# A change to a kernel

A Trainium2 kernel in raw Bass. Each change is traced through the code before it is run; then its result is given, and at the end why.

## The inputs

From the reference program:

~~~python
D_MODEL = 1024
BATCH = 1
SEQ = 256
DEPTH = 2
N_MIXERS = 2
N_CONV = (DEPTH + 1) // 2
N_NSA = DEPTH // 2
CONV_WIDTH = 31
HEAD_DIM = 64
N_HEADS = D_MODEL // HEAD_DIM
N_KV = 4
GROUP = N_HEADS // N_KV
CMP_BLOCK = 32
CMP_STRIDE = 16
CMP_HIDDEN = 256
SLC_BLOCK = 64
N_SEL = 16
WINDOW = 512
Q_BLOCK = 32
ROPE_THETA = 10000.0
NSA_IN = N_HEADS * HEAD_DIM + 6 * N_KV * HEAD_DIM + 3 * N_HEADS
N_GROUPS = 4
EXPERTS_PER_GROUP = 8
N_EXPERTS = N_GROUPS * EXPERTS_PER_GROUP
EXPERT_TOPK = 2
D_EXPERT = 512
EXPERT_BLOCK = 256
PLE_DIM = 256
EPS = 1e-6
NEG = -1e30
kernel_name = "hybrid_conv_nsa_hmoe_ple"
_drawn_inputs = setup_inputs
def setup_inputs(seed: int = 0) -> dict:
    key = jax.random.key(seed)
    ks = iter(jax.random.split(key, 40))
    D, F = D_MODEL, D_EXPERT
    def nrm(shape, fan_in):
        return jax.random.normal(next(ks), shape, jnp.float32) * (fan_in ** -0.5)
    def gain(shape):
        return 1.0 + 0.02 * jax.random.normal(next(ks), shape, jnp.float32)
    def small(shape, s=0.02):
        return s * jax.random.normal(next(ks), shape, jnp.float32)
    x = jax.random.normal(next(ks), (BATCH, SEQ, D), jnp.float32)
    p = jax.random.normal(next(ks), (DEPTH, BATCH, SEQ, PLE_DIM), jnp.float32)
    offset = jax.random.randint(next(ks), (BATCH, 1), 0, 1024, dtype=jnp.int32)
    positions = (offset + jnp.arange(SEQ, dtype=jnp.int32)[None, :]).astype(jnp.int32)
    return {
        "x": x, "p": p, "positions": positions,
        "g_mix": gain((DEPTH, D)), "g_ffn": gain((DEPTH, D)), "g_ple": gain((DEPTH, D)),
        "conv_w_pw1": nrm((N_CONV, D, 2 * D), D), "conv_b_pw1": small((N_CONV, 2 * D)),
        "conv_w_dw": nrm((N_CONV, CONV_WIDTH, D), CONV_WIDTH), "conv_b_dw": small((N_CONV, D)),
        "conv_ln_g": gain((N_CONV, D)), "conv_ln_b": small((N_CONV, D)),
        "conv_w_pw2": nrm((N_CONV, D, D), D), "conv_b_pw2": small((N_CONV, D)),
        "nsa_w_in": nrm((N_NSA, D, NSA_IN), D),
        "nsa_q_norm": gain((N_NSA, HEAD_DIM)), "nsa_k_norm": gain((N_NSA, 3, HEAD_DIM)),
        "nsa_cmp_pe": small((N_NSA, 2, CMP_BLOCK, HEAD_DIM), 0.1),
        "nsa_cmp_w1": nrm((N_NSA, 2, CMP_BLOCK * HEAD_DIM, CMP_HIDDEN), CMP_BLOCK * HEAD_DIM),
        "nsa_cmp_w2": nrm((N_NSA, 2, CMP_HIDDEN, HEAD_DIM), CMP_HIDDEN),
        "nsa_w_out": nrm((N_NSA, N_HEADS * HEAD_DIM, D), N_HEADS * HEAD_DIM),
        "moe_w_rg": nrm((DEPTH, D, N_GROUPS), D), "moe_b_rg": small((DEPTH, N_GROUPS), 0.01),
        "moe_w_re": nrm((DEPTH, D, N_EXPERTS), D), "moe_b_re": small((DEPTH, N_EXPERTS), 0.01),
        "moe_w_gate": nrm((DEPTH, N_EXPERTS, D, F), D), "moe_w_up": nrm((DEPTH, N_EXPERTS, D, F), D),
        "moe_w_down": nrm((DEPTH, N_EXPERTS, F, D), F),
        "ple_w_proj": nrm((DEPTH, PLE_DIM, D), PLE_DIM), "ple_w_gate": nrm((DEPTH, D, D), D),
    }
def setup_inputs(seed=0):
    import zlib
    import numpy as np
    out = dict(_drawn_inputs(seed))
    spreads = {}
    factors = {'g_ple': 8.0, 'nsa_q_norm': 8.0, 'nsa_k_norm': 8.0, 'moe_b_rg': 2.769, 'moe_b_re': 4.107}
    for name, (base, spread) in spreads.items():
        noise = np.random.default_rng([zlib.crc32(name.encode()), seed]).standard_normal(out[name].shape)
        drawn = base * np.exp(spread * noise) if base else spread * noise
        out[name] = __import__('jax').numpy.asarray(drawn.astype(out[name].dtype))
    for name, factor in factors.items():
        out[name] = (out[name] * factor).astype(out[name].dtype)
    return out
~~~

## The kernel

This version passes the check below. Parts that the changes do not touch are left out, as marked.

~~~python
from contextlib import ExitStack
import numpy as np
import concourse.bass as bass
from concourse import mybir
ALU = mybir.AluOpType
ACT = mybir.ActivationFunctionType
F32 = mybir.dt.float32
I32 = mybir.dt.int32
AX = mybir.AxisListType
P = 128
DEPTH = 2
D = 1024
T = 256
NT = T // P
KD = D // P
TAPS = 31
HEADS, DH, NKV = 16, 64, 4
CMP_STRIDE, CMP_BLOCK, CMP_HID = 16, 32, 256
NC_ = T // CMP_STRIDE - 1
NG, NE, NEG_E = 4, 32, 8
# ... lines 21 to 23 left out
EPS = 1e-6
NEG = -1e30
BIGI = 1000.0
MAGIC = 12582912.0
# ... lines 28 to 35 stand in the diff
BGU, BGX, BHT, BY = 4, 5, 6, 7
H_DVE = [0, 4, 6, 10, 14, 16, 20]
H_ACT = [0, 0, 2, 2, 2, 4, 4]
RS_BEFORE = [0, 2, 4, 6, 9, 11]
ROW_MIX, ROW_FFN, ROW_PLE, ROW_BPW1, ROW_BDW, ROW_LNG, ROW_LNB, NROWS = 0, 16, 32, 48, 64, 72, 80, 88
def build(nc, x, p, positions, g_mix, g_ffn, g_ple, conv_w_pw1, conv_b_pw1, conv_w_dw, conv_b_dw,
# ... lines 42 to 44 left out
    with ExitStack() as ctx:
        def sb(name, shape, dt=F32):
            return ctx.enter_context(nc.sbuf_tensor(name, shape, dt))
        def sem(name):
            return ctx.enter_context(nc.semaphore(name))
        PS = ctx.enter_context(nc.psum_tensor("PS", [P, 8, 512], F32))
# ... lines 51 to 53 left out
        hn = sb("hn", [P, NT, D])
        xnT = sb("xnT", [P, KD, T])
        ppw = sb("ppw", [P, 4096])
        ident = sb("ident", [P, P])
        ones = sb("ones", [P, P])
        upper = sb("upper", [P, P])
        cmask = sb("cmask", [P, 2, P])
        vecT = sb("vecT", [P, NROWS])
        g8 = sb("g8", [P, 2, 8])
        wr = sb("wr", [P, DEPTH, KD, NG + NE])
        rowb = sb("rowb", [1, DEPTH * (NG + NE)])
        rstd = sb("rstd", [P, 2, NT])
        iot = sb("iot", [P, 32])
        ioti = sb("ioti", [P, 32], I32)
        iot256 = sb("iot256", [P, 32])
        iote = sb("iote", [P, 32])
        diot = sb("diot", [P, 32])
        thr = sb("thr", [P, 7])
# ... lines 72 to 85 stand in the diff
        eqr = carve(512).rearrange("p (a t) -> p a t", a=2)
        wT = [carve(256) for _ in range(2)]
# ... lines 88 to 121 left out
        off[0] = 0
# ... lines 123 to 149 left out
        mcol = carve(8)
        Pb2 = carve(1536)
        off[0] = 0
        sgm = [carve(256) for _ in range(2)]
# ... lines 154 to 164 stand in the diff
        wproj = ppw[:, 2048:4096].rearrange("p (c d) -> p c d", c=2)
        pin = ppw[:, 0:512].rearrange("p (t d) -> p t d", t=NT)
# ... lines 167 to 171 left out
        def dense(buf):
            return buf.rearrange("p (k n) -> p k n", k=KD)
        WB = [wb[:, i, :] for i in range(3)]
        R0 = [ring[:, 0, 4096 * i:4096 * (i + 1)] for i in range(3)]
        R1 = [ring[:, 1, 4096 * i:4096 * (i + 1)] for i in range(3)]
        PW1 = [WB[0], WB[1], WB[2], R1[0]]
        PW2 = [R1[1], R1[2]]
        w_last = WB[1].rearrange("p (k f) -> p k f", k=8)
        cv0 = ppw[:, 0:KD * (T + TAPS - 1)].rearrange("p (k q) -> p k q", k=KD)
        cT = hn[:, :, :].rearrange("p t (k q) -> p (t k) q", q=T)
        S = ring[:, 1, :]
# ... lines 183 to 190 left out
        Pc = ppw[:, 3072:4096].rearrange("p (t n e) -> p t n e", t=2, n=16)
        pT = S[:, 3072:6144].rearrange("p (b n) -> p b n", b=2)
        Pb = [x_.rearrange("p (i n) -> p i n", i=2) for x_ in (ppw[:, 0:1536], ppw[:, 1536:3072], Pb2)]
# ... lines 194 to 207 stand in the diff
        gu_in = [sem(f"gu_in{i}") for i in range(2)]
        last_in = sem("last_in")
        dn_in = [sem(f"dn_in{i}") for i in range(2)]
        out_st = sem("out_st")
        c_pool, c_dve, c_act = sem("c_pool"), sem("c_dve"), sem("c_act")
        const_ok = sem("const_ok")
        vtr, vec_ok = sem("vtr"), sem("vec_ok")
        h_dve, h_act = sem("h_dve"), sem("h_act")
        ssq_ok, var_ok, rs_ok, hn_dve, hn_act, tr_ok = sem("ssq_ok"), sem("var_ok"), sem("rs_ok"), sem("hn_dve"), sem("hn_act"), sem("tr_ok")
        xt_dve, xt_act = sem("xt_dve"), sem("xt_act")
        pw1_mm, sig_ok, glu_ok, conv_ok, lnmm, ln_c, ln_sq, ln_r, silu_ok, out_mm = [
            sem(s) for s in ("pw1_mm", "sig_ok", "glu_ok", "conv_ok", "lnmm", "ln_c", "ln_sq",
                             "ln_r", "silu_ok", "out_mm")]
        ptr, pT_ok, pp_mm, pp_ok = sem("ptr"), sem("pT_ok"), sem("pp_mm"), sem("pp_ok")
# ... lines 222 to 250 left out
        def _(sp):
            def cols(w, n):
                return w.rearrange("(k p) n -> p k n", p=P)[:, :, 512 * n:512 * (n + 1)]
            def gate_up_load(L, e, to, g, done):
                sp.dma_start(to, (moe_w_gate, moe_w_up)[g][L, e].rearrange("(p k) f -> p (k f)", k=8)).then_inc(done, 16)
# ... lines 256 to 265 left out
            def experts(L):
# ... lines 267 to 269 left out
                if L == 1:
                    expert(1, NE - 2, 0, NE + NE - 3)
                    sp.wait_ge(gu_mm, NE + NE - 2)
                    gate_up_load(1, NE - 1, R1[1], 1, gu_in[1])
# ... lines 274 to 290 stand in the diff
                    o = P * (c0 % 4)
                    sp.dma_start(dense(PW1[2 * (c0 // 4) + g])[:, :, o:o + P * (c1 - c0)], w).then_inc(pw1_in[i], 16)
            for n in range(2):
                sp.dma_start(dense(PW2[n]), cols(conv_w_pw2[0], n)).then_inc(w2_in[n], 16)
            expert(0, 0, 0)
            sp.wait_ge(pw1_mm, 4)
# ... lines 297 to 308 stand in the diff
            for n, b in ((3, 0), (4, 1), (0, 2)):
                if n == 0:
                    sp.wait_ge(y_mm, NE - 1)
                sp.dma_start(dense(R0[b]), cols(nsa_w_in[0], n)).then_inc(in_in[n], 16)
# ... lines 313 to 315 left out
            sp.dma_start(pei[0:16, :, :], nsa_cmp_pe[0].rearrange("s (j u) e -> j s (u e)", u=2)).then_inc(att_in, 16)
            for m, v in enumerate((nsa_q_norm[0:1, :], nsa_k_norm[0, 1:2, :], nsa_k_norm[0, 2:3, :], nsa_k_norm[0, 0:1, :])):
                sp.dma_start(gn[:, m, :], v.broadcast_to([P, DH])).then_inc(att_in, 16)
            sp.dma_start(invb, inv_freq.broadcast_to([P, DH // 2])).then_inc(att_in, 16)
            for s in range(2):
                sp.dma_start(w2c[:, s, :, :], nsa_cmp_w2[0, s].rearrange("(c p) n -> p c n", p=P)).then_inc(att_in, 16)
            sp.wait_ge(pl_mm, 3)
            sp.dma_start(dense(WB[0]), cols(nsa_w_in[0], 1)).then_inc(in_in[1], 16)
            sp.wait_ge(pl_mm, 4)
            sp.dma_start(WB[1].rearrange("p (j n) -> p j n", j=16),
                         nsa_cmp_w1[0, 0].rearrange("(j p) n -> p j n", p=P)).then_inc(w2_in[0], 16)
# ... lines 327 to 353 left out
        def _(pe):
            def norm_T(a, t):
                pe.wait_ge(hn_act if t else hn_dve, a + 1)
                for k in range(KD):
                    i = pe.transpose(PS[:, 4 + 2 * t + k // 4, (k % 4) * P:(k % 4 + 1) * P],
                                     hn[:, t, k * P:(k + 1) * P], ident[:, :])
                    if k % 4 == 3:
                        i.then_inc(tr_ok, 1)
            def xnT_ready(a, k, t):
                pe.wait_ge(xt_dve if k < 4 else xt_act, 2 * a + t + 1)
            def tokens_out(w, bank, t, done, a=None, lhs=xnT, start=True):
                for k in range(KD):
                    if a is not None:
                        xnT_ready(a, k, t)
                    i = pe.matmul(PS[:, bank, :], lhs[:, k, t * P:(t + 1) * P], w[:, k, :],
# ... lines 369 to 375 stand in the diff
                i.then_inc(ptr, 1)
# ... lines 377 to 384 stand in the diff
                i.then_inc(pp_mm, 1)
# ... lines 386 to 419 stand in the diff
                        xnT_ready(0, k, 1)
# ... lines 421 to 452 stand in the diff
                    for j in range(4):
                        i = pe.matmul(PS[32 * j:32 * j + 32, BGX, 0:Q4].rearrange("q (p c) -> q p c", c=2), lhs[:, t, :], rows[:, j],
# ... lines 455 to 480 left out
            def scatter(w):
# ... lines 482 to 484 left out
                                      ysb[32 * j:32 * j + 32, :], start=False, stop=False, skip_group_check=True)
# ... lines 486 to 497 stand in the diff
                        xnT_ready(a, k, t)
                        i = pe.matmul(o, xnT[:, k, t * P:(t + 1) * P], wr[:, L, k, :], start=False, stop=(k == KD - 1))
# ... lines 500 to 504 left out
                pe.wait_ge(const_ok, 2)
# ... lines 506 to 515 left out
                def rows(v, bk):
# ... lines 517 to 625 left out
            def q_products(t):
                for n in range(2):
                    pe.wait_ge(in_in[n], 16)
# ... lines 629 to 637 left out
            for s in range(2):
                i = pe.transpose(PS[:, 7, 16 * s:16 * s + 16], pei[0:16, s, :], ident[0:16, 0:16])
# ... lines 640 to 646 stand in the diff
                    i = pe.matmul(PS[0:60, s, 0:256], Bc[:, s, j, :, :].rearrange("p g n -> p (g n)"), w1[:, j, :], start=(j == 0), stop=(j == 15))
# ... lines 648 to 750 left out
            for hp in range(8):
                if hp < 5:
                    scores(hp + 3)
                pv(hp)
# ... lines 755 to 768 stand in the diff
            g = nc.gpsimd
            own = [0]
            def link(i):
                own[0] += 1
                i.then_inc(c_pool, 1)
                pool.wait_ge(c_pool, own[0])
# ... lines 775 to 784 left out
            link(g.iota(ioti[:, :], pattern=[[1, 32]], base=0, channel_multiplier=0))
# ... lines 786 to 792 stand in the diff
            def build_sel(c32, to, count, base, ok):
# ... lines 794 to 799 left out
            def build_wT(cc, to, count, base, ok):
                g.tensor_scalar(eqr, srow, cc, None, ALU.is_equal).then_inc(count, 1)
# ... lines 802 to 805 left out
            def moe(L):
                g0 = (NE + 1) * L
                pool.wait_ge(const_ok, 2)
# ... lines 809 to 852 left out
            link(g.tensor_scalar(iot256[:, :], iot[:, :], 256.0, None, ALU.add))
# ... lines 854 to 876 stand in the diff
            rsqrt(5, rstd[:, 1, 0:1])
# ... lines 878 to 880 left out
            pool.wait_ge(h_dve, H_DVE[3])
            link(g.memset(mka, 0.0))
            link(g.memset(mk1, 1.0))
            for t in range(NT):
# ... lines 885 to 891 stand in the diff
                for s in range(2):
# ... lines 893 to 900 left out
        def _(act):
            own = [0]
            def link(i):
                own[0] += 1
                i.then_inc(c_act, 1)
                act.wait_ge(c_act, own[0])
            def norm_half(a):
                if a == 0:
                    act.wait_ge(x_in, 16 * NT)
                else:
                    act.wait_ge(h_dve, H_DVE[a])
                    if H_ACT[a]:
                        act.wait_ge(h_act, H_ACT[a])
                nc.scalar.activation(hn[:, 1, :], h[:, 1, :], ACT.Square, accum_out=rstd[:, 0, 1:2]).then_inc(ssq_ok, 1)
                act.wait_ge(rs_ok, RS_BEFORE[a] + 2)
                nc.scalar.activation(hn[:, 1, :], h[:, 1, :], ACT.Copy, scale=rstd[:, 1, 1:2]).then_inc(hn_act, 1)
            def xnT_copy(a, row, t):
                act.wait_ge(tr_ok, 4 * a + 2 * t + 2)
                for k in range(4, KD):
# ... lines 920 to 945 stand in the diff
                if c >= 2:
                    act.wait_ge(glu_ok, c - 1)
                nc.scalar.activation(sgm[c % 2], PS[:, c % 4, T:2 * T], ACT.Sigmoid,
# ... lines 949 to 967 stand in the diff
                nc.scalar.copy(pT2, PS[:, 4, :].rearrange("p (c q) -> p c q", c=2)).then_inc(pT_ok, 1)
                def products(n):
# ... lines 970 to 976 stand in the diff
                nc.scalar.activation(sm[:, 4, :], sm[:, 3, :], ACT.Exp).then_inc(rt_e, 1)
                products(1)
# ... lines 979 to 984 left out
                nc.scalar.copy(xg, PS[:, BGX, 0:Q4]).then_inc(xg_ok, 1)
                act.wait_ge(rt_row, 3 * L + 1)
                nc.scalar.copy(wrow, PS[:, 7, :].rearrange("p (a q) -> p a q", a=2)).then_inc(row_act, 1)
# ... lines 988 to 1101 left out
            for hp in range(8):
                if hp >= 1:
                    heads_out(hp - 1)
                for b in (1, 2):
                    act.wait_ge(t_mm, 3 * hp + b + 1)
                    nc.scalar.copy(pT[:, hp % 2, 512 * b:512 * (b + 1)], PS[:, 4 + b, :]).then_inc(pt_act, 1)
# ... lines 1108 to 1112 left out
        def _(dve):
            v = nc.vector
            own = [0]
            def link(i):
                own[0] += 1
                i.then_inc(c_dve, 1)
                dve.wait_ge(c_dve, own[0])
            def bc(ap, dims):
                return ap.broadcast_to(dims)
            def square_sum(a):
# ... lines 1123 to 1129 stand in the diff
                v.tensor_scalar(rstd[:, 1, t:t + 1], rstd[:, 0, t:t + 1], 1.0 / D, EPS, ALU.mult, ALU.add).then_inc(var_ok, 1)
            def scale_half(a):
                dve.wait_ge(rs_ok, RS_BEFORE[a] + 1)
                v.tensor_scalar(hn[:, 0, :], h[:, 0, :], rstd[:, 1, 0:1], None, ALU.mult).then_inc(hn_dve, 1)
            def xnT_copy(a, row, t):
                dve.wait_ge(tr_ok, 4 * a + 2 * t + 1)
                v.tensor_tensor(xnT[:, 0:4, t * P:(t + 1) * P], PS[:, 4 + 2 * t, :].rearrange("p (k q) -> p k q", k=4),
                                bc(vecT[:, row:row + 4].unsqueeze(2), [P, 4, P]), ALU.mult).then_inc(xt_dve, 1)
            def norm(a, row):
                square_sum(a)
                dve.wait_ge(ssq_ok, a + 1)
# ... lines 1141 to 1205 stand in the diff
                link(v.tensor_reduce(mx_, vals, AX.X, ALU.max))
                link(v.tensor_tensor(onehot, vals, bc(mx_.unsqueeze(2), [P, 2, n]), ALU.is_equal))
                link(v.tensor_tensor(onehot, onehot, bc(diot[:, 0:n].unsqueeze(1), [P, 2, n]), ALU.mult))
# ... lines 1209 to 1217 left out
            def hT_copy():
# ... lines 1219 to 1225 stand in the diff
                lg, le = R[:, :, 0:NG], R[:, :, NG:NG + NE]
                first_of(lg, sm[:, 0, :], og, sm[:, 1, :], NG)
# ... lines 1228 to 1232 left out
                v.tensor_tensor(dg, lg, bc(sm[:, 0, :].unsqueeze(2), [P, 2, NG]), ALU.subtract).then_inc(rt_d, 1)
# ... lines 1234 to 1237 left out
                v.tensor_tensor(sm[:, 3, :], sm[:, 6, :], sm[:, 2, :], ALU.subtract).then_inc(rt_d, 1)
# ... lines 1239 to 1312 left out
                for t in range(NT):
                    for n in range(2):
# ... lines 1315 to 1319 left out
                        hs = h[:, t, 512 * n:512 * (n + 1)]
# ... lines 1321 to 1390 left out
            for i_, (t, lo, n) in enumerate(((0, 16, 8), (1, 16, 8), (0, 0, 16), (1, 0, 16))):
# ... lines 1392 to 1399 left out
                x_ = raw[:, t, lo:lo + n, :]
                link(v.tensor_tensor(x_, x_, bc(ssn[:, 24:24 + n].unsqueeze(2), [P, n, 64]), ALU.mult))
                for m, lo2, nn in (((0, 0, 16),) if lo == 0 else ((1, 16, 4), (2, 20, 4))):
                    x_ = raw[:, t, lo2:lo2 + nn, :]
# ... lines 1404 to 1467 left out
            def factors(hp):
# ... lines 1469 to 1481 left out
                for i_ in range(2):
                    for t in range(2 - i_):
                        for s in range(2):
                            n = 4 * i_ + 2 * t + s
                            x_ = Pb[hp % 3][:, i_, 256 * t + 128 * (t + 1) * s:256 * t + 128 * (t + 1) * (s + 1)]
                            i = v.tensor_scalar(x_, x_, fac[:, hp % 2, n:n + 1], None, ALU.mult)
# ... lines 1488 to 1494 stand in the diff
            i.then_inc(sc_d, 1)
# ... lines 1496 to 1498 left out
            v.tensor_tensor(pc3, pc3, bc(cst[:, 0, :].unsqueeze(2), [P, 32, NC_]), ALU.subtract).then_inc(sc_d, 1)
# ... lines 1500 to 1508 left out
            v.tensor_tensor(Pc[:, :, :, 0:NC_], Pc[:, :, :, 0:NC_], bc(mk1.unsqueeze(2), [P, 2, 16, NC_]), ALU.mult).then_inc(sc_p, 1)
            dve.wait_ge(sct_mm, 1)
            v.tensor_copy(PcT[:, 2:4, :], PS[:, 5, :].rearrange("p (k q) -> p k q", k=2)).then_inc(pct_ok, 1)
            for hp in range(8):
# ... lines 1513 to 1516 left out
                    dve.wait_ge(o_mm, hp - 1)
# ... lines 1518 to 1528 stand in the diff
        'nsa_cmp_pe', 'nsa_cmp_w1', 'nsa_cmp_w2', 'nsa_w_out', 'moe_w_rg', 'moe_b_rg', 'moe_w_re', 'moe_b_re',
        'moe_w_gate', 'moe_w_up', 'moe_w_down', 'ple_w_proj', 'ple_w_gate']
# ... lines 1531 to 1546 left out
~~~

## The check

Each version is built for the chip and then run in the instruction-level simulator with its race detector on. The run must end, and the outputs must be finite and agree with the reference within bounds. A version can fail by a data race, a semaphore race, a deadlock, NaN or inf, wrong values, a read of memory that it has not written, or a refusal by the build. The simulator fills memory that was never written with NaN and refuses most reads of bytes that still belong to an earlier tile.

## Change 1, to the kernel above

~~~diff
--- before.py
+++ after.py
@@ -28,8 +28,11 @@
 TWO_PI = (6.28125, 1.9350051879882812e-3, 3.0199159819567e-7)
 PI_LO = 3.1415925
 PW1_PARTS = ((0, 1), (1, 2), (2, 4), (4, 8))
-PE_TAPS, POOL_TAPS = 6, 5
-N_VEC, N_MISC, N_ATT = 9, 8 + 6, 8
+PE_TAPS, STACK = 16, 4
+RUNS = PE_TAPS // STACK
+DVE_TAPS = TAPS - PE_TAPS
+XW = T + STACK * (RUNS - 1)
+N_VEC, N_MISC, N_ATT = 7, 8 + 6, 8
 SCALE = DH ** -0.5
 ROPE_THETA = 10000.0
 ACC = 0
@@ -72,14 +75,15 @@
         extc = sb("extc", [P, 1])
         nhalf = sb("nhalf", [P, 1])
         colp = sb("colp", [P, 1])
+        stk = sb("stk", [P, 32])
         xtot = sb("xtot", [P, 1])
         tab = sb("tab", [P, 2, NE], I32)
-        A = sb("arena", [P, 4424])
+        A = sb("arena", [P, 4400])
         off = [0]
         def carve(n):
             a = off[0]
             off[0] += n
-            assert off[0] <= 4424, off[0]
+            assert off[0] <= 4400, off[0]
             return A[:, a:a + n]
         srow = carve(512).rearrange("p (a t) -> p a t", a=2)
         wrow = carve(512).rearrange("p (a t) -> p a t", a=2)
@@ -154,11 +158,13 @@
         prow = carve(512)
         mu, var = prow[:, 0:256], prow[:, 256:512]
         wdw = carve(8 * TAPS).rearrange("p (c w) -> p c w", c=8)
-        accb = [carve(256) for _ in range(2)]
-        dgb = carve(2 * PE_TAPS * P).rearrange("p (b i q) -> p b i q", b=2, i=PE_TAPS)
-        pac = [ppw[:, 2304:2560], ppw[:, 2560:2816]]
-        ptm = ppw[:, 2816:3072]
-        bpw2 = carve(1024)[0:1, :]
+        accb = carve(256)
+        wst = carve(8 * 4 * RUNS).rearrange("p (q c m) -> p q c m", q=4, c=8)
+        xst = [x_.rearrange("p (q u) -> p q u", q=4) for x_ in (ppw[:, 2304:2304 + 4 * XW], carve(4 * XW))]
+        dgb = [x_.rearrange("p (q m s) -> p q m s", q=4, m=RUNS) for x_ in (ppw[:, 3392:3392 + 512], carve(512))]
+        npv = carve(256)
+        sqb = [carve(256) for _ in range(2)]
+        bpw2 = xnT[0:1, 4:8, :].rearrange("p k q -> p (k q)")
         wdw_rows = ppw[0:TAPS, 3072:4096]
         posi = sb("posi", [P, 4], I32)
         pp = ppw[:, 0:2048].rearrange("p (t d) -> p t d", t=NT)
@@ -194,14 +200,14 @@
         PcT = S[:, 6144:7168].rearrange("p (c q) -> p c q", c=4)
         qT = hn[:, :, :].rearrange("p t (k q) -> p (t k) q", q=T)
         kT = xnT[:, :, :].rearrange("p (s g) q -> p s g q", s=2)
-        x_in, vec_in, misc_in, p_in = sem("x_in"), sem("vec_in"), sem("misc_in"), sem("p_in")
+        x_in, vec_in, misc_in, emb_in = sem("x_in"), sem("vec_in"), sem("misc_in"), sem("emb_in")
         g8_in = sem("g8_in")
         pw1_in = [sem(f"pw1_in{i}") for i in range(4)]
         w2_in = [sem(f"w2_in{i}") for i in range(2)]
         ple_in = [sem(f"ple_in{i}") for i in range(2)]
-        proj_in = sem("proj_in")
-        att_in, gate_in, mask_ok = sem("att_in"), sem("gate_in"), sem("mask_ok")
-        tap_mm, dg_ok, ptap_ok, root_in, root_ok = sem("tap_mm"), sem("dg_ok"), sem("ptap_ok"), sem("root_in"), sem("root_ok")
+        att_in, gate_in = sem("att_in"), sem("gate_in")
+        tap_mm, dg_ok, wdw_in, root_in, root_ok = sem("tap_mm"), sem("dg_ok"), sem("wdw_in"), sem("root_in"), sem("root_ok")
+        xst_act, xst_dve = sem("xst_act"), sem("xst_dve")
         x_bld = sem("x_bld")
         pe_step, pool_step = sem("pe_step"), sem("pool_step")
         in_in = [sem(f"in_in{i}") for i in range(5)]
@@ -274,17 +280,10 @@
                     sp.wait_ge(y_mm, NE + NE - 2)
                     down_load(1, NE - 1, R1[2], dn_in[1])
             def embeddings(L):
-                sp.dma_start(pin, p[L, 0].rearrange("(t q) d -> q t d", q=P)).then_inc(p_in, 16)
-                sp.dma_start(wproj, ple_w_proj[L].rearrange("(c p) d -> p c d", p=P)).then_inc(proj_in, 16)
+                sp.dma_start(pin, p[L, 0].rearrange("(t q) d -> q t d", q=P)).then_inc(emb_in, 16)
+                sp.dma_start(wproj, ple_w_proj[L].rearrange("(c p) d -> p c d", p=P)).then_inc(emb_in, 16)
             for t in range(NT):
                 sp.dma_start(h[:, t, :], x[0, t * P:(t + 1) * P, :]).then_inc(x_in, 16)
-            for r, v in ((ROW_MIX, g_mix), (ROW_FFN, g_ffn), (ROW_PLE, g_ple), (ROW_BPW1, conv_b_pw1),
-                         (ROW_BDW, conv_b_dw), (ROW_LNG, conv_ln_g), (ROW_LNB, conv_ln_b)):
-                rows = v.shape[0] * v.shape[1] // P
-                sp.dma_start(prow[r:r + rows, 0:P], v.rearrange("l (r c) -> (l r) c", c=P)).then_inc(vec_in, 16)
-            sp.dma_start(g8[:, :, :], g_ffn.rearrange("l (p k) -> p l k", k=8)).then_inc(g8_in, 16)
-            sp.dma_start(wdw_rows, conv_w_dw[0]).then_inc(vec_in, 16)
-            sp.dma_start(bpw2, conv_b_pw2).then_inc(vec_in, 16)
             for i, (c0, c1) in enumerate(PW1_PARTS):
                 for g in range(2):
                     w = conv_w_pw1[0].rearrange("(k p) n -> p k n", p=P)[:, :, D * g + P * c0:D * g + P * c1]
@@ -297,12 +296,14 @@
             for n in range(2):
                 sp.dma_start(dense(WB[n]), cols(ple_w_gate[0], n)).then_inc(ple_in[n], 16)
             sp.wait_ge(pw1_mm, 8)
+            sp.dma_start(bpw2, conv_b_pw2).then_inc(w2_in[0], 16)
+            gate_up_load(0, 1, R1[0], 0, gu_in[1])
             sp.dma_start(dense(WB[2]), cols(nsa_w_in[0], 2)).then_inc(in_in[2], 16)
-            gate_up_load(0, 1, R1[0], 0, gu_in[1])
             sp.wait_ge(conv_ok, KD)
             embeddings(0)
+            sp.wait_ge(out_mm, 3)
+            gate_up_load(0, 1, R1[1], 1, gu_in[1])
             sp.wait_ge(out_mm, 4)
-            gate_up_load(0, 1, R1[1], 1, gu_in[1])
             down_load(0, 1, R1[2], dn_in[1])
             experts(0)
             sp.wait_ge(gu_mm, NE - 1)
@@ -369,7 +370,7 @@
                                   start=start and k == 0, stop=(k == KD - 1))
                 i.then_inc(done, 1)
             def embeddings_T(L):
-                pe.wait_ge(p_in, 16 * (L + 1))
+                pe.wait_ge(emb_in, 32 * (L + 1))
                 for c in range(2):
                     for t in range(NT):
                         i = pe.transpose(PS[:, 4, (2 * c + t) * P:(2 * c + t + 1) * P], pin[:, t, c * P:(c + 1) * P], ident[:, :])
@@ -377,8 +378,7 @@
             def embedding_product(L, n, t):
                 if (n, t) == (0, 0):
                     pe.wait_ge(pT_ok, L + 1)
-                    pe.wait_ge(proj_in, 16 * (L + 1))
-                    pe.wait_ge(h_dve, H_DVE[3 * L + 1] - 2)
+                    pe.wait_ge(h_dve, H_DVE[3 * L + 1])
                 for c in range(2):
                     i = pe.matmul(PS[:, 2 * n + t, :], pT2[:, c, t * P:(t + 1) * P],
                                   wproj[:, c, 512 * n:512 * (n + 1)], start=(c == 0), stop=(c == 1))
@@ -386,34 +386,45 @@
             pe.wait_ge(const_ok, 1)
             pe.wait_ge(vec_in, 16 * N_VEC)
             pe.transpose(PS[:, 0, 0:NROWS], prow[0:NROWS, 0:P], ident[0:NROWS, 0:NROWS]).then_inc(vtr, 1)
+            norm_T(0, 0)
+            norm_T(0, 1)
+            pe.wait_ge(wdw_in, 16)
             for c in range(KD):
                 i = pe.transpose(PS[:, 2, c * TAPS:(c + 1) * TAPS], wdw_rows[:, c * P:(c + 1) * P],
                                  ident[0:TAPS, 0:TAPS])
             i.then_inc(vtr, 1)
-            norm_T(0, 0)
-            norm_T(0, 1)
             def taps(c):
-                pe.wait_ge(glu_ok, c + 1)
                 pe.wait_ge(dg_ok, c + 1)
                 if c >= 2:
                     pe.wait_ge(conv_ok, c - 1)
-                for i_ in range(PE_TAPS):
-                    w = TAPS - PE_TAPS + i_
-                    i = pe.matmul(PS[:, 4 + c % 2, 0:T], dgb[:, c % 2, i_, :], cv0[:, c, w:w + T],
-                                  start=(i_ == 0), stop=(i_ == PE_TAPS - 1))
+                pe.wait_ge(xst_act, c + 1)
+                pe.wait_ge(xst_dve, c + 1)
+                for m in range(RUNS):
+                    for q in range(4):
+                        i = pe.matmul(PS[32 * q:32 * q + 32, 4 + c % 2, 0:T], dgb[c % 2][:, q, m, :],
+                                      xst[c % 2][:, q, STACK * m:STACK * m + T], start=(m == 0), stop=(m == RUNS - 1))
                 i.then_inc(tap_mm, 1)
-            def channel_sum(c):
-                pe.wait_ge(conv_ok, c + 1)
+            def pivot_sum():
+                pe.wait_ge(conv_ok, 1)
+                pe.matmul(PS[:, 6, T:2 * T], ones[:, :], cT[:, 0, :], start=True, stop=True).then_inc(lnmm, 1)
+            def channel_sums(c):
+                if c < 2:
+                    pe.wait_ge(ln_c, c + 1)
+                else:
+                    pe.wait_ge(conv_ok, c + 1)
                 i = pe.matmul(PS[:, 6, 0:T], ones[:, :], cT[:, c, :], start=(c == 0), stop=(c == KD - 1))
                 if c == KD - 1:
                     i.then_inc(lnmm, 1)
+                pe.wait_ge(ln_sq, c + 1)
+                i = pe.matmul(PS[:, 7, 0:T], ones[:, :], sqb[c % 2], start=(c == 0), stop=(c == KD - 1))
+                i.then_inc(lnmm, 1)
             for c in range(KD):
                 part = (0, 1, 2, 2, 3, 3, 3, 3)[c]
                 pe.wait_ge(pw1_in[part], 32)
                 if c >= 4:
                     pe.wait_ge(glu_ok, c - 3)
-                else:
-                    pe.wait_ge(vec_ok, 2)
+                elif c >= 1:
+                    pe.wait_ge(vec_ok, 3)
                 for g in range(2):
                     w = dense(PW1[2 * (c // 4) + g])
                     for k in range(KD):
@@ -421,32 +432,33 @@
                         i = pe.matmul(PS[:, c % 4, g * T:(g + 1) * T], w[:, k, (c % 4) * P:(c % 4 + 1) * P],
                                       xnT[:, k, :], start=(k == 0), stop=(k == KD - 1))
                 i.then_inc(pw1_mm, 1)
+                if c == 2:
+                    pivot_sum()
                 if c >= 1:
                     taps(c - 1)
                 if c >= 3:
-                    channel_sum(c - 3)
-            taps(KD - 1)
+                    channel_sums(c - 3)
+            channel_sums(KD - 3)
+            pe.wait_ge(w2_in[0], 32)
             for n in range(2):
                 for t in range(NT):
                     pe.matmul(PS[:, 2 * n + t, :], ones[0:1, :], bpw2[:, 512 * n:512 * (n + 1)], start=True, stop=False)
-            for c in range(KD - 3, KD):
-                channel_sum(c)
-            for c in range(KD):
-                pe.wait_ge(ln_sq, c + 1)
-                i = pe.matmul(PS[:, 7, 0:T], ones[:, :], xnT[:, c, :], start=(c == 0), stop=(c == KD - 1))
-            i.then_inc(lnmm, 1)
-            for n in range(2):
-                pe.wait_ge(w2_in[n], 16)
-                for t in range(NT):
-                    if (n, t) == (1, 1):
+            taps(KD - 1)
+            for c in range(KD - 2, KD):
+                channel_sums(c)
+            pe.wait_ge(w2_in[1], 16)
+            for t in range(NT):
+                for n in range(2):
+                    if (t, n) == (1, 0):
                         embeddings_T(0)
+                    if (t, n) == (1, 1):
+                        pe.wait_ge(pT_ok, 1)
+                        norm_T(1, 0)
                     for k in range(KD):
-                        pe.wait_ge(silu_ok, k + 1)
-                        i = pe.matmul(PS[:, 2 * n + t, :], cT[:, k, t * P:(t + 1) * P], dense(PW2[n])[:, k, :],
+                        pe.wait_ge(silu_ok, KD * t + k + 1)
+                        i = pe.matmul(PS[:, 2 * n + t, :], xnT[:, k, t * P:(t + 1) * P], dense(PW2[n])[:, k, :],
                                       start=False, stop=(k == KD - 1))
                     i.then_inc(out_mm, 1)
-            embedding_product(0, 0, 0)
-            embedding_product(0, 0, 1)
             def gather(lhs):
                 for t in range(NT):
                     rows = hn[:, t, :].rearrange("q (p j c) -> q j p c", j=4, c=2)
@@ -486,12 +498,14 @@
                 return i
             def moe(L):
                 a = 3 * L + 1
-                norm_T(a, 0)
-                norm_T(a, 1)
                 pe.wait_ge(misc_in, 16 * N_MISC)
                 xnT_ready(a, 4, 0)
                 xnT_ready(a, 0, 0)
                 for t in range(NT):
+                    if t == 1:
+                        embedding_product(L, 0, 0)
+                        embedding_product(L, 0, 1)
+                        norm_T(a, 1)
                     o = PS[:, BGU, 64 * t:64 * t + 36]
                     pe.matmul(o, ones[0:1, :], rowb[0:1, 36 * L:36 * (L + 1)], start=True, stop=False)
                     for k in range(KD):
@@ -640,7 +654,7 @@
             i.then_inc(xpt_mm, 1)
             q_products(1)
             for s in range(2):
-                pe.wait_ge(w2_in[s], 32)
+                pe.wait_ge(w2_in[s], 48 - 16 * s)
                 pe.wait_ge(B_ok, s + 1)
                 w1 = (WB[1] if s == 0 else WB[2]).rearrange("p (j n) -> p j n", j=16)
                 for j in range(16):
@@ -755,14 +769,15 @@
                 if hp < 7:
                     probs_T(hp + 1)
             pe.wait_ge(o_ok, 8)
-            for n in range(2):
-                pe.wait_ge(in_in[n], 32)
-                for t in range(NT):
-                    if (n, t) == (1, 1):
+            for t in range(NT):
+                for n in range(2):
+                    pe.wait_ge(in_in[n], 32)
+                    if (t, n) == (1, 0):
                         embeddings_T(1)
+                    if (t, n) == (1, 1):
+                        pe.wait_ge(pT_ok, 2)
+                        norm_T(4, 0)
                     tokens_out(dense(WB[n]), 2 * n + t, t, out_mm, lhs=OT)
-            embedding_product(1, 0, 0)
-            embedding_product(1, 0, 1)
             moe(1)
         @block.gpsimd
         def _(pool):
@@ -786,7 +801,8 @@
             link(g.tensor_copy(iot[:, :], ioti[:, :]))
             for q in range(4):
                 link(g.iota(ioti[32 * q:32 * q + 32, 0:1], pattern=[[0, 1]], base=0, channel_multiplier=1))
-            g.tensor_copy(colp[:, :], ioti[:, 0:1]).then_inc(const_ok, 1)
+            link(g.tensor_copy(colp[:, :], ioti[:, 0:1]))
+            g.memset(mcol[:, 6:7], 0.0).then_inc(const_ok, 1)
             def rsqrt(n, x):
                 pool.wait_ge(var_ok, n)
                 g.tensor_tensor(x, x, nhalf[0:x.shape[0], 0:1].broadcast_to(list(x.shape)), ALU.pow).then_inc(rs_ok, 1)
@@ -854,23 +870,14 @@
             link(g.tensor_scalar(iote[:, :], iot[:, :], 256.0, None, ALU.mult))
             link(g.tensor_scalar(diot[:, :], iot[:, :], -1.0, float(NE), ALU.mult, ALU.add))
             g.tensor_scalar(thr[:, :], iot[:, 1:8], float(SLOTS), None, ALU.mult).then_inc(const_ok, 1)
+            link(g.tensor_scalar(stk[:, :], iot[:, :], colp[:, 0:1], None, ALU.is_equal))
+            pool.wait_ge(vec_ok, 3)
             for c in range(KD):
-                pool.wait_ge(glu_ok, c + 1)
                 if c >= 2:
-                    pool.wait_ge(conv_ok, c - 1)
-                for i_ in range(POOL_TAPS):
-                    w = TAPS - PE_TAPS - POOL_TAPS + i_
-                    u = cv0[:, c, w:w + T]
-                    if i_ == 0:
-                        g.tensor_scalar(pac[c % 2], u, wdw[:, c, w:w + 1], None, ALU.mult).then_inc(c_pool, 1)
-                        own[0] += 1
-                    else:
-                        link(g.tensor_scalar(ptm, u, wdw[:, c, w:w + 1], None, ALU.mult))
-                        i = g.tensor_tensor(pac[c % 2], pac[c % 2], ptm, ALU.add)
-                        if i_ < POOL_TAPS - 1:
-                            link(i)
-                i.then_inc(ptap_ok, 1)
-                pool.wait_ge(ptap_ok, c + 1)
+                    pool.wait_ge(tap_mm, c - 1)
+                shape = [P, 4, RUNS, 32]
+                g.tensor_tensor(dgb[c % 2], stk[:, :].unsqueeze(1).unsqueeze(1).broadcast_to(shape),
+                                wst[:, :, c, :].unsqueeze(3).broadcast_to(shape), ALU.mult).then_inc(dg_ok, 1)
             rsqrt(3, rstd[:, 1, 0:1])
             rsqrt(4, rstd[:, 1, 1:2])
             moe(0)
@@ -885,7 +892,7 @@
                 for m, f in ((mka, NEG), (mk1, 0.0)):
                     link(g.affine_select(out=m[:, t, :], in_=m[:, t, :], compare_op=ALU.is_ge, fill=f,
                                          base=t * P - (CMP_BLOCK - 1), pattern=[[-CMP_STRIDE, NC_]], channel_multiplier=1))
-            g.memset(mcol[:, 2:3], 0.0).then_inc(mask_ok, 1)
+            g.memset(mcol[:, 2:3], 0.0).then_inc(const_ok, 1)
             rsqrt(9, mcol[0:60, 1:2])
             for hp in range(8):
                 pool.wait_ge(s_fac, hp + 1)
@@ -920,26 +927,41 @@
                     i = nc.scalar.activation(xnT[:, k, t * P:(t + 1) * P], PS[:, 5 + 2 * t, (k - 4) * P:(k - 3) * P], ACT.Copy,
                                              scale=vecT[:, row + k:row + k + 1])
                 i.then_inc(xt_act, 1)
-            def norm(a, row, then=None):
+            def norm(a, row):
                 norm_half(a)
                 if a == 0:
-                    act.wait_ge(vec_ok, 2)
+                    act.wait_ge(vec_ok, 1)
                 for t in range(NT):
                     xnT_copy(a, row, t)
-                if then is not None:
-                    then()
             def fill2(dst, src):
                 act.dma_start(dst, src, allow_slow_non_contiguous=True).then_inc(misc_in, 16)
-            for L in range(DEPTH):
-                fill2(wr[:, L, :, 0:NG], moe_w_rg[L].rearrange("(k p) n -> p k n", p=P))
-                fill2(wr[:, L, :, NG:], moe_w_re[L].rearrange("(k p) n -> p k n", p=P))
-                fill2(rowb[0:1, 36 * L:36 * L + NG], moe_b_rg[L:L + 1, :])
-                fill2(rowb[0:1, 36 * L + NG:36 * (L + 1)], moe_b_re[L:L + 1, :])
-            for t in range(NT):
-                fill2(posi[:, t:t + 1], positions[0:1, t * P:(t + 1) * P].rearrange("o q -> q o"))
-            for g in range(NKV):
-                fill2(posi[NC_ * g:NC_ * (g + 1), 2:3],
-                      positions[0:1, CMP_BLOCK - 1:T:CMP_STRIDE].rearrange("o q -> q o"))
+            def small_loads(c):
+                if c in (2, 3):
+                    L = c - 2
+                    fill2(wr[:, L, :, 0:NG], moe_w_rg[L].rearrange("(k p) n -> p k n", p=P))
+                    fill2(wr[:, L, :, NG:], moe_w_re[L].rearrange("(k p) n -> p k n", p=P))
+                    fill2(rowb[0:1, 36 * L:36 * L + NG], moe_b_rg[L:L + 1, :])
+                    fill2(rowb[0:1, 36 * L + NG:36 * (L + 1)], moe_b_re[L:L + 1, :])
+                elif c == 4:
+                    for t in range(NT):
+                        fill2(posi[:, t:t + 1], positions[0:1, t * P:(t + 1) * P].rearrange("o q -> q o"))
+                elif c == 5:
+                    for g in range(NKV):
+                        fill2(posi[NC_ * g:NC_ * (g + 1), 2:3],
+                              positions[0:1, CMP_BLOCK - 1:T:CMP_STRIDE].rearrange("o q -> q o"))
+            def squares(c):
+                if c < 2:
+                    act.wait_ge(ln_c, c + 1)
+                else:
+                    act.wait_ge(conv_ok, c + 1)
+                    act.wait_ge(lnmm, c)
+                nc.scalar.activation(sqb[c % 2], cT[:, c, :], ACT.Square).then_inc(ln_sq, 1)
+            for r, v in ((ROW_MIX, g_mix), (ROW_FFN, g_ffn), (ROW_PLE, g_ple), (ROW_BPW1, conv_b_pw1),
+                         (ROW_BDW, conv_b_dw), (ROW_LNG, conv_ln_g), (ROW_LNB, conv_ln_b)):
+                rows = v.shape[0] * v.shape[1] // P
+                act.dma_start(prow[r:r + rows, 0:P], v.rearrange("l (r c) -> (l r) c", c=P)).then_inc(vec_in, 16)
+            act.dma_start(wdw_rows, conv_w_dw[0]).then_inc(wdw_in, 16)
+            act.dma_start(g8[:, :, :], g_ffn.rearrange("l (p k) -> p l k", k=8)).then_inc(g8_in, 16)
             norm(0, ROW_MIX)
             for c in range(KD):
                 act.wait_ge(pw1_mm, c + 1)
@@ -949,19 +971,25 @@
                                      bias=vecT[:, ROW_BPW1 + 8 + c:ROW_BPW1 + 9 + c]).then_inc(sig_ok, 1)
                 if c >= 2:
                     act.wait_ge(tap_mm, c - 1)
-                for i_ in range(PE_TAPS):
-                    w = TAPS - PE_TAPS + i_
-                    i = nc.scalar.activation(dgb[:, c % 2, i_, :], ident[:, :], ACT.Copy, scale=wdw[:, c, w:w + 1])
-                i.then_inc(dg_ok, 1)
-            for c in range(KD):
-                act.wait_ge(ln_c, c + 1)
-                nc.scalar.activation(xnT[:, c, :], cT[:, c, :], ACT.Square).then_inc(ln_sq, 1)
+                act.wait_ge(glu_ok, c + 1)
+                for j in range(STACK - 1):
+                    for q in range(4):
+                        i = nc.scalar.copy(xst[c % 2][32 * j:32 * j + 32, q, :],
+                                           cv0[32 * q:32 * q + 32, c, DVE_TAPS + j:DVE_TAPS + j + XW])
+                i.then_inc(xst_act, 1)
+                if c >= 2:
+                    squares(c - 2)
+                small_loads(c)
+            for c in range(KD - 2, KD):
+                squares(c)
             act.wait_ge(root_in, 1)
             nc.scalar.activation(var, var, ACT.Sqrt).then_inc(root_ok, 1)
-            for c in range(KD):
-                act.wait_ge(ln_r, c + 1)
-                nc.scalar.activation(cT[:, c, :], cT[:, c, :], ACT.Silu, scale=vecT[:, ROW_LNG + c:ROW_LNG + c + 1],
-                                     bias=vecT[:, ROW_LNB + c:ROW_LNB + c + 1]).then_inc(silu_ok, 1)
+            for t in range(NT):
+                for c in range(KD):
+                    act.wait_ge(ln_r, KD * t + c + 1)
+                    q = slice(t * P, (t + 1) * P)
+                    nc.scalar.activation(xnT[:, c, q], cT[:, c, q], ACT.Silu, scale=vecT[:, ROW_LNG + c:ROW_LNG + c + 1],
+                                         bias=vecT[:, ROW_LNB + c:ROW_LNB + c + 1]).then_inc(silu_ok, 1)
             def moe(L):
                 a = 3 * L + 1
                 act.wait_ge(ptr, L + 1)
@@ -970,7 +998,10 @@
                     for t in range(NT):
                         act.wait_ge(pp_mm, 4 * L + 2 * n + t + 1)
                         nc.scalar.copy(pp[:, t, 512 * n:512 * (n + 1)], PS[:, 2 * n + t, :]).then_inc(pp_ok, 1)
-                norm(a, ROW_FFN + 8 * L, lambda: products(0))
+                xnT_copy(a, ROW_FFN + 8 * L, 0)
+                norm_half(a)
+                xnT_copy(a, ROW_FFN + 8 * L, 1)
+                products(0)
                 act.wait_ge(rt_d, 2 * L + 1)
                 nc.scalar.activation(eg, dg, ACT.Exp).then_inc(rt_e, 1)
                 act.wait_ge(rt_d, 2 * L + 2)
@@ -1123,7 +1154,7 @@
                 if a > 0 and H_ACT[a]:
                     dve.wait_ge(h_act, H_ACT[a])
                 if a > 0:
-                    dve.wait_ge(h_dve, H_DVE[a] - (2 if a == 3 else 0))
+                    dve.wait_ge(h_dve, H_DVE[a] - (2 if a in (1, 3, 4) else 0))
                 link(v.tensor_tensor_reduce(hn[:, 0, :], h[:, 0, :], h[:, 0, :], 1.0, 0.0, ALU.mult, ALU.add, rstd[:, 0, 0:1]))
                 mean_square(0)
             def mean_square(t):
@@ -1141,65 +1172,96 @@
                 mean_square(1)
                 scale_half(a)
                 if a == 0:
-                    first_columns()
+                    dve.wait_ge(vtr, 1)
+                    v.tensor_copy(vecT[:, :], PS[:, 0, 0:NROWS]).then_inc(vec_ok, 1)
+                    dve.wait_ge(vec_ok, 1)
                 for t in range(NT):
                     xnT_copy(a, row, t)
             def first_columns():
-                dve.wait_ge(vtr, 1)
-                v.tensor_copy(vecT[:, :], PS[:, 0, 0:NROWS]).then_inc(vec_ok, 1)
                 dve.wait_ge(vtr, 2)
-                v.tensor_copy(wdw, PS[:, 2, 0:8 * TAPS].rearrange("p (c w) -> p c w", c=8)).then_inc(vec_ok, 1)
-                dve.wait_ge(vec_ok, 2)
+                taps = PS[:, 2, 0:8 * TAPS].rearrange("p (c w) -> p c w", c=8)
+                link(v.tensor_copy(wdw, taps))
+                for j in range(STACK):
+                    for q in range(4):
+                        i = v.tensor_copy(wst[32 * j:32 * j + 32, q, :, :],
+                                          taps[32 * q:32 * q + 32, :, DVE_TAPS + j::STACK])
+                i.then_inc(vec_ok, 2)
+                dve.wait_ge(vec_ok, 3)
                 link(v.memset(cv0[:, :, 0:TAPS - 1], 0.0))
             dve.wait_ge(x_in, 16 * NT)
             norm(0, ROW_MIX)
+            first_columns()
             def glu(c):
                 dve.wait_ge(sig_ok, c + 1)
                 v.scalar_tensor_tensor(out=cv0[:, c, TAPS - 1:], in0=PS[:, c % 4, 0:T],
                                        scalar=vecT[:, ROW_BPW1 + c:ROW_BPW1 + c + 1], in1=sgm[c % 2],
                                        op0=ALU.add, op1=ALU.mult).then_inc(glu_ok, 1)
-            glu(0)
+            def stack_copies(c):
+                if c >= 2:
+                    dve.wait_ge(tap_mm, c - 1)
+                j = STACK - 1
+                for q in range(4):
+                    i = v.tensor_copy(xst[c % 2][32 * j:32 * j + 32, q, :],
+                                      cv0[32 * q:32 * q + 32, c, DVE_TAPS + j:DVE_TAPS + j + XW])
+                i.then_inc(xst_dve, 1)
+            def taps_out(c):
+                dve.wait_ge(tap_mm, c + 1)
+                v.tensor_tensor(cT[:, c, :], PS[:, 4 + c % 2, 0:T], cT[:, c, :], ALU.add).then_inc(conv_ok, 1)
             for c in range(KD):
+                glu(c)
                 dve.wait_ge(glu_ok, c + 1)
+                stack_copies(c)
+                if c >= 1:
+                    taps_out(c - 1)
                 if c == 0:
                     dve.wait_ge(tr_ok, 4)
-                nv = TAPS - PE_TAPS - POOL_TAPS
-                for w in range(nv):
-                    o = cT[:, c, :] if w % 2 == 0 else accb[0]
+                if c == 2:
+                    dve.wait_ge(conv_ok, 2)
+                    dve.wait_ge(lnmm, 1)
+                    link(v.tensor_scalar(npv, PS[:, 6, T:2 * T], -1.0 / P, None, ALU.mult))
+                    for k in range(2):
+                        v.tensor_tensor(cT[:, k, :], cT[:, k, :], npv, ALU.add).then_inc(ln_c, 1)
+                for w in range(DVE_TAPS):
+                    o = cT[:, c, :] if w % 2 == 0 else accb
                     u = cv0[:, c, w:w + T]
                     if w == 0:
                         i = v.tensor_scalar(o, u, wdw[:, c, w:w + 1], vecT[:, ROW_BDW + c:ROW_BDW + c + 1], ALU.mult, ALU.add)
-                    elif w == 1:
+                    elif w == 1 and c < 2:
                         i = v.tensor_scalar(o, u, wdw[:, c, w:w + 1], None, ALU.mult)
                     else:
-                        i = v.scalar_tensor_tensor(out=o, in0=u, scalar=wdw[:, c, w:w + 1], in1=o, op0=ALU.mult, op1=ALU.add)
+                        i = v.scalar_tensor_tensor(out=o, in0=u, scalar=wdw[:, c, w:w + 1], in1=npv if w == 1 else o,
+                                                   op0=ALU.mult, op1=ALU.add)
                     i.then_inc(c_dve, 1)
                     own[0] += 1
                     if w >= 1:
                         dve.wait_ge(c_dve, own[0] - 1)
-                if c + 1 < KD:
-                    glu(c + 1)
                 dve.wait_ge(c_dve, own[0])
-                dve.wait_ge(tap_mm, c + 1)
-                dve.wait_ge(ptap_ok, c + 1)
-                link(v.tensor_tensor(accb[1], PS[:, 4 + c % 2, 0:T], pac[c % 2], ALU.add))
-                link(v.tensor_tensor(cT[:, c, :], cT[:, c, :], accb[0], ALU.add))
-                v.tensor_tensor(cT[:, c, :], cT[:, c, :], accb[1], ALU.add).then_inc(conv_ok, 1)
-                dve.wait_ge(conv_ok, c + 1)
-            dve.wait_ge(lnmm, 1)
+                link(v.tensor_tensor(cT[:, c, :], cT[:, c, :], accb, ALU.add))
+            taps_out(KD - 1)
+            dve.wait_ge(lnmm, KD + 1)
+            dve.wait_ge(conv_ok, KD)
+            dve.wait_ge(ln_c, 2)
+            msq = sgm[0]
             link(v.tensor_scalar(mu, PS[:, 6, 0:T], 1.0 / D, None, ALU.mult))
+            link(v.tensor_tensor(msq, mu, mu, ALU.mult))
+            link(v.tensor_scalar(msq, msq, -EPS, None, ALU.add))
+            dve.wait_ge(lnmm, KD + 2)
+            v.scalar_tensor_tensor(out=var, in0=PS[:, 7, 0:T], scalar=1.0 / D, in1=msq, op0=ALU.mult, op1=ALU.subtract).then_inc(root_in, 1)
             for c in range(KD):
                 v.tensor_tensor(cT[:, c, :], cT[:, c, :], mu, ALU.subtract).then_inc(ln_c, 1)
-            dve.wait_ge(lnmm, 2)
-            v.tensor_scalar(var, PS[:, 7, 0:T], 1.0 / D, EPS, ALU.mult, ALU.add).then_inc(root_in, 1)
-            dve.wait_ge(root_ok, 1)
-            link(v.reciprocal(var, var))
-            dve.wait_ge(ln_c, KD)
+                if c == 1:
+                    dve.wait_ge(root_ok, 1)
+                    link(v.reciprocal(var[:, 0:P], var[:, 0:P]))
+                if c >= 1:
+                    for k in ((0, 1) if c == 1 else (c,)):
+                        dve.wait_ge(ln_c, k + 3)
+                        v.tensor_tensor(cT[:, k, 0:P], cT[:, k, 0:P], var[:, 0:P], ALU.mult).then_inc(ln_r, 1)
+            link(v.reciprocal(var[:, P:], var[:, P:]))
             for c in range(KD):
-                v.tensor_tensor(cT[:, c, :], cT[:, c, :], var, ALU.mult).then_inc(ln_r, 1)
-            for n in range(2):
-                for t in range(NT):
-                    dve.wait_ge(out_mm, 2 * n + t + 1)
+                v.tensor_tensor(cT[:, c, P:], cT[:, c, P:], var[:, P:], ALU.mult).then_inc(ln_r, 1)
+            def add_mixer(L, t):
+                for n in range(2):
+                    dve.wait_ge(out_mm, 4 * L + 2 * t + n + 1)
                     hs = h[:, t, 512 * n:512 * (n + 1)]
                     v.tensor_tensor(hs, PS[:, 2 * n + t, :], hs, ALU.add).then_inc(h_dve, 1)
             def first_of(vals, mx_, onehot, key, n):
@@ -1219,7 +1281,14 @@
                 return v.tensor_copy(hT, PS[:, BHT, 0:128].rearrange("p (c s) -> p c s", c=2))
             def moe(L):
                 a = 3 * L + 1
-                norm(a, ROW_FFN + 8 * L)
+                add_mixer(L, 0)
+                square_sum(a)
+                scale_half(a)
+                xnT_copy(a, ROW_FFN + 8 * L, 0)
+                add_mixer(L, 1)
+                dve.wait_ge(ssq_ok, a + 1)
+                mean_square(1)
+                xnT_copy(a, ROW_FFN + 8 * L, 1)
                 dve.wait_ge(const_ok, 2)
                 dve.wait_ge(rt_mm, L + 1)
                 R = PS[:, BGU, 0:128].rearrange("p (t e) -> p t e", t=2)
@@ -1488,7 +1557,7 @@
                 i.then_inc(s_sclv, 1)
             maxes(0)
             link(v.memset(Pc[:, :, :, NC_:], 0.0))
-            dve.wait_ge(mask_ok, 1)
+            dve.wait_ge(const_ok, 3)
             dve.wait_ge(sc_mm, 1)
             i = v.tensor_tensor(Pc[:, :, :, 0:NC_], PS[:, 7, :].rearrange("p (t m n) -> p t m n", t=NT, m=HEADS)[:, :, :, 0:NC_],
                                 bc(mka.unsqueeze(2), [P, NT, HEADS, NC_]), ALU.add)
@@ -1518,11 +1587,6 @@
                 v.tensor_copy(pT[:, hp % 2, 0:512], PS[:, 4, :]).then_inc(pt_dve, 1)
                 if hp < 7:
                     factors(hp + 1)
-            for n in range(2):
-                for t in range(NT):
-                    dve.wait_ge(out_mm, 4 + 2 * n + t + 1)
-                    hs = h[:, t, 512 * n:512 * (n + 1)]
-                    v.tensor_tensor(hs, PS[:, 2 * n + t, :], hs, ALU.add).then_inc(h_dve, 1)
             moe(1)
 _INS = ['x', 'p', 'positions', 'g_mix', 'g_ffn', 'g_ple', 'conv_w_pw1', 'conv_b_pw1', 'conv_w_dw', 'conv_b_dw',
         'conv_ln_g', 'conv_ln_b', 'conv_w_pw2', 'conv_b_pw2', 'nsa_w_in', 'nsa_q_norm', 'nsa_k_norm',
~~~

### Trace

1. Hunks in order.
- Constants: 16 taps on PE in 4 runs of 4 stacked, 15 on DVE, `XW` = 268, `N_VEC` = 7.
- Buffers: `stk` added, arena 4400, new `accb`, `wst`, `xst`, `dgb`, `npv`, `sqb`; `bpw2` moves into `xnT[0:1, 4:8]`.
- Semaphores: `emb_in`, `wdw_in`, `xst_act`, `xst_dve`; `mask_ok` folds into `const_ok`.
- SP: small loads leave; `bpw2` after `pw1_mm` 8; R1[1] load after `out_mm` 3.
- PE: stacked `taps`, `pivot_sum`, `channel_sums`, t-major PW2 loop reading `xnT`, norm_T(a,0) pulled inside it.
- Pool: builds `dgb`; ACT: stack copies, squares, per-half Silu into `xnT`.
- DVE: `wst`, `npv` pivot, variance by E[x²]−mu², per-half `add_mixer`, and square_sum's wait lowered for a in (1, 3, 4).

2. Shapes. Last slice of `cv0`: 15+3+268 = 286 = T+TAPS−1, the row's end. `taps[..., 15+j::4]` yields 4 taps for each j (j=3: 18, 22, 26, 30), equal to `RUNS`. Row 32j+r of `dgb` holds the weight of channel 32q+r at column r, since `colp` restarts each 32 partitions. Run m shifts by 4m, so tap 15+j+4m is met. Output partitions 32q each have `start=(m == 0)`, and the Trainium skill's PSUM page says clearing goes by bank × quadrant, so the four q groups do not disturb each other.

3. Space. The printed conv carves sum to 512+512+248+256+128+1072+512+256+512 = 4008 of 4400. In `ppw`: `cv0` ends at 2288, `xst[0]` spans 2304–3376, `dgb[0]` spans 3392–3904. `wdw_rows` (3072–4096) overlaps both. Pool waits `vec_ok` 3, issued after DVE consumed the transposes; ACT's first stack copy waits `glu_ok` 1, later on DVE than `first_columns`. Both writes are behind the read.

4. `vec_ok`: vecT gives 1, the last wst copy adds 2, total 3. Pool and PE for c ≥ 1 wait 3, protecting PS bank 2. At c=0 PE overwrites bank 0, whose vecT read precedes DVE's `xnT_copy`; `xnT_ready` covers it.

5. Can the pivot deadlock? PE at c=1 issues taps(0); DVE at c=1 does taps_out(0), `conv_ok` 1. PE at c=2 does products, pivot (`lnmm` 1), taps(1). DVE at c=2 does glu(2), stack, taps_out(1) to `conv_ok` 2, waits `lnmm` 1, writes `npv` and raises `ln_c` to 2. channel_sums(0) at PE c=3 waits `ln_c` 1, so its bank 6 write follows the `npv` read. No cycle appears.

6. `lnmm` counts: pivot 1, each square sum 1, and c=7 gives an extra. squares(2) waits 2 (pivot plus sums of 0), squares(7) waits 7 (sums through 5). DVE waits 9 = 1+7+1 for the mean and 10 for the variance. `ln_c` ends at 10, and `ln_c >= k + 3` at k=7 is 10. The constants agree. Variance: `msq` = mu²−EPS, subtracted from E[x²]; correct for pivoted data, whose offset is the same for all channels (c ≥ 2 get `npv` at w=1, 0 and 1 by the extra add).

7. Could the bias matmuls, now before taps(7), hit bank 3 while glu(7) reads it? PE first ran channel_sums(5), waiting `ln_sq` 6. ACT issues squares(5) in trip c=7 after `act.wait_ge(glu_ok, c + 1)` = 8. That wait closes bank 3, sigmoid included.

8. `bpw2` lands after `pw1_mm` 8, when all reads of old xnT are done, and PE waits `w2_in[0]` 32. Silu writes xnT[4:] only after `root_ok`, behind `lnmm` 10, behind those bias matmuls on PE. Later `w2_in` waits are 48 and 32, matching three and two loads. R1[1] is PW2[0], last used by (t,n)=(1,0), the third `out_mm`. Clean.

9. `hn` around the half-wise mixer. `cT = hn[:, :, :].rearrange("p t (k q) -> p (t k) q", q=T)`, so cT[:, 0:4, :] is exactly hn[:, 0, :]. ACT in the second half reads `cT[:, c, q]` with q = 128:256 for c = 0..3, raising `silu_ok` to 9..12.
DVE's moe(0): add_mixer(0, 0) waits `out_mm` 1, 2, then square_sum(1). H_ACT[1] is 0; `h_dve` waits 4−2 = 2, its own increments. Then `tensor_tensor_reduce(hn[:, 0, :], ...)` writes all 1024 columns.
Is that write behind Silu numbers 9..12? `out_mm` 2 is (t,n)=(0,1), whose PE waits are `silu_ok` 1..8. PE waits 9 only at (1,0), which raises `out_mm` 3, and DVE looks at that only in add_mixer(0, 1), later. DVE's last ACT waits were `root_ok` and earlier. DVE itself raised `ln_r` 9..16, but that orders ACT after DVE, not the reverse. Nothing printed orders the four reads of cT[:, 0:4, 128:256] before the write. square_sum is printed whole between its def and `def mean_square`, leaving no hidden wait. In the earlier code `h_dve` 4 implied `out_mm` 4 and so `silu_ok` 8, all Silus; splitting dropped that.
In time the ACT reads probably finish while PE streams n=1, so values may be right, but the order is only luck. scale_half's second write of hn[:, 0, :] waits `rs_ok` from Pool, which depends on DVE's `var_ok`, with no ACT link either.

10. Remaining places. norm_T(1,0) at (1,1) needs `hn_dve` 2; Pool rsqrt(3) follows the dgb loop, no cycle. `pT_ok` 1 protects bank 4. xnT_copy(1, ·, 0) writes columns 0:128, whose PE readers ended by `out_mm` 2. ACT's norm_half writes hn[:, 1, :] after waiting `h_dve` 4, which implies `out_mm` 4 and so `silu_ok` 16, all its own Silus. norm_T(1,1) uses banks 6, 7, router t=0 bank 4 after `xnT_ready(a, 0, 0)`. For L=1 `out_mm` 6 follows all score products reading qT; the place of OT is left out.

11. Weighing: shapes, counts and the pivot hold. Step 9 is an unordered read and write of SBUF between ACT and DVE, present on every schedule as a missing edge, though timing may hide it from values. No deadlock or build fault was found ahead of it. The forecast is a reported data race on `hn`/`cT`.

Verdict before the run: it fails with a data race (chance of passing: 19 in 100).

### Result

The version failed with a data race.

~~~text
RaceCondition: Single-core race (core 0)
WRITE(hn) without proper synchronization with prior op READ(hn) which is Activation instruction #155, but this WRITE is only synchronized with Activation instructions through #154.
Prior Instruction I-3910 : ACT Activation wait:S[ln_r]>=9 out=[dt.float32@xnT_set+128:[[2048, 128], [1, 128]]] in=[dt.float32@hn_set+128:[[2048, 128], [1, 128]], dt.float32@vecT_set+80:[[88, 128], [1, 1]], dt.float32@vecT_set+72:[[88, 128], [1, 1]], 0] func=ActivationFunctionType.Silu  update:S[silu_ok]++1
Current Instruction I-4959 : DVE TENSOR_TENSOR_REDUCE wait:S[h_dve]>=2 out=[dt.float32@hn_set:[[2048, 128], [1, 1024]], dt.float32@rstd_set:[[4, 128], [1, 1]]] in=[dt.float32@h_set:[[2048, 128], [1, 1024]], dt.float32@h_set:[[2048, 128], [1, 1024]], 0, 1] isa_opcode=174 verify=True op_name=TENSOR_TENSOR_REDUCE rd1_en=True subdim=0 shape=CustomDveShape.TTSS imm2=0.0 row=1 perf_max=0 stateful=False 
~~~

## Trying a fix

Step 9 found this fault: DVE I-4959, the `tensor_tensor_reduce` waiting only `h_dve` 2, overwrites `hn[:, 0, :]`, while ACT I-3910, Silu number 9 at `ln_r` 9, reads it. Silus 9 to 12 read that half, so DVE needs `silu_ok` 12 before `square_sum(1)`.

~~~diff
--- before.py
+++ after.py
@@ -1283,4 +1283,5 @@
                 a = 3 * L + 1
                 add_mixer(L, 0)
+                dve.wait_ge(silu_ok, KD + KD // 2)
                 square_sum(a)
                 scale_half(a)
~~~

Count 12 covers every second-half Silu of channels 0 to 3; later Silus read `hn[:, 1, :]`. DVE has already raised `ln_r` to 16, so the wait cannot close a cycle, and increments 13 to 16 follow on ACT in order. In layer 1 it already holds. The risk is a second fault hidden by this one, most likely in the half-wise mixer of layer 1, where the place of `OT` is not printed. Chance of passing: 77 in 100.

The patched version passed the check.

The run confirms that the wait for `silu_ok` 12 closes the reported race without a deadlock; the patched version was not run on a chip. The patch cures the fault with the smallest count that covers the four reads. It gives up only the overlap of `square_sum(1)` with Silus 9 to 12. In layer 1 the wait adds no order, and the place of `OT` is not printed.

## Why change 1 failed

The deciding rule is in the Trainium skill's overview: engines run in parallel unless a semaphore orders them, and unsynced access to the same memory is a real hazard. Before the change, `h_dve` 4 implied `out_mm` 4 and so `silu_ok` 8, then the count of all Silus. On a chip the square output could replace Silu's inputs. Whether the timing ever allows it is not run.

The trace in hindsight. The forecast was right, by the real cause. Step 9 decided it: it names the view, the write, `out_mm` 2 against `silu_ok` 8, and the first unordered read at 9, which the message confirms. One wording in step 4 is loose, and harmless: "Pool and PE for c ≥ 1 wait 3", but PE waits for `vec_ok` 3 only at c = 1 to 3, and from c = 4 it waits for `glu_ok` c−3. Step 1 lists `a` = 3 among the lowered waits of `square_sum`, but that wait was already lowered before the change; only 1 and 4 are new. The counts 4008 of 4400, `lnmm` 10 and `ln_c` 10 recount correctly. The passing run of the patched version, with one wait added, settles for the simulator the doubts on pivot, deadlock, `bpw2` and stacked taps. Step 10 left the place of `OT` open for L=1; the passing run reports no fault there.

To carry over. When a stage is split into halves and a wait on its full count is lowered, list every buffer the next stage overwrites, views included, and check that the smaller count, or some other wait, still covers the other half's reads and writes by each engine.
